# A change to a kernel

A Trainium2 kernel in raw Bass. Each change is traced through the code before it is run; then its result is given, and at the end why.

## The inputs

From the reference program:

~~~python
D_MODEL = 1024
BATCH = 1
SEQ = 512
DEPTH = 1
CHUNK = 64
Q_BLOCK = 128
MEM_TOKENS = 256
D_MIX = D_MODEL
RWKV_HEAD = 64
RWKV_WIDTH = D_MIX // 2
RWKV_HEADS = RWKV_WIDTH // RWKV_HEAD
DECAY_LORA = 64
AAA_LORA = 64
GATE_LORA = 128
RWKV_COLS = 3 * RWKV_WIDTH + DECAY_LORA + AAA_LORA + GATE_LORA
GN_EPS = 64e-5
DIFF_WIDTH = D_MIX - RWKV_WIDTH
DIFF_HEADS = 4
DIFF_VDIM = DIFF_WIDTH // DIFF_HEADS
DIFF_QKDIM = DIFF_VDIM // 2
DIFF_COLS = 3 * DIFF_WIDTH
D_IN_TOTAL = RWKV_COLS + DIFF_COLS
MEM_HEADS = 4
MEM_HEAD_DIM = D_MODEL // MEM_HEADS
D_FF = 4 * D_MODEL
RMS_EPS = 1e-5
NEG_INF = -1e30
DEPTH_2 = 2
HEAD_DIM = 128
EPS = 1e-6
N_HEADS_A = 4
A_WIDTH = N_HEADS_A * HEAD_DIM
IDX_HEADS = 8
IDX_DIM = 64
IDX_TOPK_MAX = 256
N_HEADS_B = 4
GLA_DK = 64
GLA_DV = 128
GLA_GATE_RANK = 16
GLA_TAU = 16.0
B_WIDTH = N_HEADS_B * GLA_DV
N_HEADS_C = 8
C_WIDTH = N_HEADS_C * HEAD_DIM
SB_QBLOCK = 128
ROPE_THETA = 500000.0
ROPE_FRACTION = 4
D_FF_2 = 4 * D_MODEL
def setup_inputs(seed=0):
    out = dict(first_inputs(seed))
    for name, value in second_inputs(seed + 1).items():
        if name != "x":
            out[name + "_2"] = value
    return out
def setup_inputs(seed=0):
    import zlib
    import numpy as np
    out = dict(_drawn_inputs(seed))
    spreads = {}
    factors = {'a0': 2.705,
     'k_k': 2.719,
     'lnx_b': 4.222,
     'norm_mem_w': 6.081,
     'norm_src_w': 4.614,
     'gq_a_2': 8.0,
     'gk_a_2': 8.0,
     'g_gla_2': 6.909,
     'gq_c_2': 8.0,
     'gk_c_2': 8.0}
    for name, (base, spread) in spreads.items():
        noise = np.random.default_rng([zlib.crc32(name.encode()), seed]).standard_normal(out[name].shape)
        drawn = base * np.exp(spread * noise) if base else spread * noise
        out[name] = __import__('jax').numpy.asarray(drawn.astype(out[name].dtype))
    for name, factor in factors.items():
        out[name] = (out[name] * factor).astype(out[name].dtype)
    return out
~~~

## The kernel

This version passes the check below. Parts that the changes do not touch are left out, as marked.

~~~python
from contextlib import ExitStack
import math
import numpy as np
import concourse.bass as bass
from concourse import mybir
F32 = mybir.dt.float32
F32R = mybir.dt.float32r
ACT = mybir.ActivationFunctionType
ALU = mybir.AluOpType
AX = mybir.AxisListType
P = 128
S = 512
KT = 8
# ... lines 14 to 19 left out
STREAM = [("rwkv_lora", 2), ("rwkv_k", 4), ("rwkv_r", 4), ("rwkv_v", 4),
# ... lines 21 to 26 left out
          ("c_in", 24), ("out_c", 8),
          ("up2a", 16), ("down2a", 16), ("up2b", 16), ("down2b", 16)]
UNIT = {}
UNITS = 0
for _name, _n in STREAM:
# ... lines 32 to 42 stand in the diff
    CO[_name] = (N_CONST, _n)
    N_CONST += _n
VECS = [("norm_mix", 8), ("norm_mem", 8), ("norm_src", 8), ("norm_mlp", 8), ("norm_final", 8),
# ... lines 46 to 57 left out
def constants():
# ... lines 59 to 64 left out
    put("ident", np.eye(P))
    put("ones", np.ones((P, P)))
    put("bd_ones", (row // 64 == col // 64) * 1.0)
# ... lines 68 to 107 left out
        self.sems, self.own, self.n, self.latest = sems, own, {}, None
    def inc(self, name=None):
        name = name or self.own
        self.n[name] = self.n.get(name, 0) + 1
        self.latest = (self.sems[name], self.n[name])
        return self.sems[name], 1
def build(nc, x_d, mem_d, w_d, c_d, v_d, out_d, stop=None):
    ctx = ExitStack()
    with ctx:
        def sb(name, shape):
            return ctx.enter_context(nc.sbuf_tensor(name, shape, F32))
# ... lines 119 to 124 left out
        H = sb("H", [P, KT, S])
        HN, (HNR,) = sb_both("HN", [P, KT, S])
        W = sb("W", [P, RING, KT * P])
        WH = ctx.enter_context(nc.sbuf_tensor("WH", [P, 2, KT * P], F32R))
        WL = ctx.enter_context(nc.sbuf_tensor("WL", [P, 2, KT * P], F32R))
        NA = 61
        AR, AR_PARTS = sb_both("AR", [P, NA, S])
        C = sb("C", [P, N_CONST])
# ... lines 133 to 139 stand in the diff
                 "sc_mm", "sc_max", "sc_exp", "prob", "tr_mm", "tr_ev", "pv_mm", "o_ev",
                 "on_sq", "on_mm", "on_rs", "on_out",
                 "ch_in", "ch_tr", "ch_trev", "ch_aq", "ch_aqev", "ch_t0", "ch_t0ev", "lv_x", "lv_xev", "lv_y", "lv_yev",
                 "w1_mm", "w1_ev", "kv_mm", "g_ev", "sa_mm", "sa_ev", "gu_mm", "y_mm", "y_ev",
                 "gn_in", "gn_mm", "gn_c", "gn_sq", "gn_rs", "mix_out",
                 "relu", "mlp_a",
                 "rope_mm", "rope_ev", "iw_tr", "iw_ev", "gate_mm", "gate_in", "gate_ln", "gb_ready", "idx_mm", "idx_r", "idx_acc",
                 "a_sq", "a_mm", "a_rs", "a_sc", "lv_d", "lv_e", "lv_in", "lvl_mm", "lvl_ev", "att",
# ... lines 148 to 153 stand in the diff
            return C[:, o + a:o + (n if b is None else b)]
        def vec(name, a=0, b=None):
            o, n = VO[name]
# ... lines 157 to 159 left out
        flat = AR[:, :, :].rearrange("p a n -> p (a n)")
# ... lines 161 to 163 left out
        SIG, CS, AG, KK, BON, GT = (AR[:, a:a + 4, :] for a in (15, 19, 23, 27, 31, 35))
        TMP = AR[:, 39:41, :]
        DQ, DK, DV = (AR[:, a:a + 4, :] for a in (41, 45, 49))
        SQ, ACC, LN, RS = AR[:, 48:56, :], AR[:, 56, :], AR[:, 57, :], AR[:, 58, :]
        PR1, PR2, PT, OSQ, OLN = AR[:, 53:55, :], AR[:, 55:57, :], AR[:, 57:59, :], AR[:, 59, :], AR[:, 60, :]
        def arr(a, b):
            return AR_PARTS[a // PART][:, a % PART:a % PART + b - a, :]
        MAH, MAL, RL = arr(0, 16), arr(16, 32), AR[:, 59:61, :]
        STEPS = {"diff": [(h, t) for h in range(4) for t in range(TT)],
                 "mem": [(h, t) for h in range(4) for t in range(TT)],
                 "A": [(h, t) for t in range(TT) for h in range(4)],
                 "C": [(h, t) for h in range(8) for t in range(TT)]}
        MAPS = {"diff": 2, "mem": 1, "A": 1, "C": 0}
# ... lines 177 to 194 left out
        def pk(a, n=1, w=None):
            return AR[:, a:a + n, :].rearrange("p a (h n) -> p (a h) n", n=w)
        AQ, BQ = pk(41, 4, 256), pk(45, 4, 256)
        TI, UI, XI = pk(49, 2, 128), pk(51, 2, 128), pk(53, 2, 128)
# ... lines 199 to 203 left out
        mview = AR[:, 0:8, :].rearrange("p a (b m) -> p (a b) m", m=MEM)
        MT, MN = mview[:, 0:8, :], mview[:, 8:16, :]
        MK = AR[:, 8:12, :].rearrange("p a (b m) -> p (a b) m", m=MEM)
# ... lines 207 to 213 stand in the diff
                  "oab": range(18, 26), "mlp1": range(40, 48), "c": range(48, 56), "oc": range(8, 16),
                  "mlp2": range(40, 48)}
        SPLIT_NO = {name: n for n, name in enumerate(SPLITS)}
        def x_full(x, k):
            return MN[:, k, :] if x == "src" else MO[:, k, :] if x == "mo" else CQ[:, k, :] if x == "oc" else HN[:, k, :]
# ... lines 219 to 225 stand in the diff
        GQ, GK, GV, OG = AR[:, 18:20, :], AR[:, 20:22, :], AR[:, 22:26, :], AR[:, 26:30, :]
        SCORE, RLU, T1 = AR[:, 30:34, :], AR[:, 35:37, :], AR[:, 37, :]
        WORK, EQ = AR[:, 35, :], AR[:, 36, :]
        SQA, RA, GB = AR[:, 38:40, :], AR[:, 40:42, :], AR[:, 42:44, :]
        GE = [AR[:, 44:46, :], AR[:, 46:48, :]]
        GQE, GKE, ATT = AR[:, 48:50, :], AR[:, 50:52, :], AR[:, 52:56, :]
        GEB, GED = AR[:, 0:2, :], AR[:, 2:4, :]
        GKT = AR[:, 38:40, :].rearrange("p a (t n) -> p (a t) n", n=256)
        GSH = AR[:, 40:42, :].rearrange("p a (t n) -> p (a t) n", n=256)
        GSQ = AR[:, 44:48, :]
        APR, APT = AR[:, 35:37, :], AR[:, 38:40, :]
# ... lines 237 to 240 left out
        VT = {"diff": 0, "mem": 4, "ab": 12, "c": 20}
# ... lines 242 to 248 left out
        CQ, CK, CV = AR[:, 0:8, :], AR[:, 8:16, :], AR[:, 16:24, :]
        CL, CN, CPR = (AR[:, a:a + 4, :] for a in (24, 28, 32))
        CR, CSQ, CRS = (AR[:, a:a + 2, :] for a in (36, 38, 40))
        CPT = AR[:, 42:46, :]
        C_ROUNDS = range(-4, 19)
        def PT_of(name):
            return {"diff": PT, "mem": MPT, "A": APT}[name]
# ... lines 256 to 264 stand in the diff
                    sp.dma_start(W[:, j, :], w_d[bass.ds(i * RING + j, 1), :, :].rearrange("a p n -> p (a n)"))\
                        .then_inc(slot_loaded[j], 16)
            for k in range(KT):
                sp.wait_ge(sems["norm_h"], RES[None] + k + 1)
                sp.dma_start(out_d[:, k, :], H[:, k, :]).then_inc(sems["stored"], 16)
            sp.wait_ge(sems["stored"], 16 * KT)
        @block.gpsimd
        def _(pool):
            def split_unit(i, j):
                pool.wait_ge(slot_loaded[j % RING], 16 * (BODY // RING * i + (j // RING + 1)))
                if not isinstance(i, int) or j >= 2:
                    pool.wait_ge(sems["w_used"], BODY * i + (j - 1))
                w = W[:, j % RING, :]
                pool.tensor_tensor(WH[:, j % 2, :], w, ones, ALU.mult).then_inc(sems["w_round"], 1)
                pool.wait_ge(sems["w_round"], BODY * i + (j + 1))
                pool.tensor_tensor(WL[:, j % 2, :], w, WH[:, j % 2, :].bitcast(F32), ALU.subtract)\
                    .then_inc(sems["w_split"], 1)
            ones = cst("ones", 0, 1).to_broadcast([P, KT * P])
            pool.wait_ge(sems["c_in"], 16)
# ... lines 284 to 289 left out
        def _(act):
            A = Count(sems, "act_step")
            ends = [0]
            def end_stage():
                ends[0] += 1
                act.drain().then_inc(sems["stage"], 1)
                act.wait_ge(sems["stage"], 3 * ends[0])
            def f(out, in_, func, **k):
                return act.activation(out, in_, func, **k)
            def rstd(n, eps, w=S):
                act.wait_ge(sems["norm_ms"], n + 1)
                f(LN[:, 0:w], PB[4][:, 0:w], ACT.Ln, scale=1.0 / 1024, bias=sc(eps)).then_inc(*A.inc())
                act.wait_ge(*A.latest)
                f(RS[:, 0:w], LN[:, 0:w], ACT.Exp, scale=-0.5).then_inc(*A.inc("norm_rs"))
            def round_x(x, norm=None):
                for k in range(KT):
                    if norm is not None:
                        act.wait_ge(sems["norm_out"], norm * KT + k + 1)
                    f(x_hi(x, k), x_full(x, k), ACT.Copy).then_inc(*A.inc("x_hi"))
# ... lines 309 to 320 stand in the diff
            f(LAME, PB[7][:, 0:2], ACT.Exp).then_inc(*A.inc("lam_exp"))
            round_x("mix", N_MIX)
            for m in range(14):
                used("rwkv_lora", m)
                f(PX[:, m, 1:PW], PB[m % 4][:, :], ACT.Copy).then_inc(*A.inc("ev_act"))
# ... lines 326 to 335 left out
            for p in range(4):
                act.wait_ge(sems["prep_mm"], 8 + p + 1)
                f(GT[:, p, :], PB[4 + p][:, :], ACT.Copy).then_inc(*A.inc("prep_act"))
            for m in range(4):
                used("diff_q", m)
                f(DQ[:, m, :], PB[(14 + m) % 4][:, :], ACT.Copy, scale=0.125).then_inc(*A.inc("ev_act"))
# ... lines 342 to 345 left out
            for p in range(4):
                f(CS[:, p, :], CS[:, p, :], ACT.Exp, scale=-0.5, bias=sc("kkb")).then_inc(*A.inc("kk_rs"))
            for m in range(4):
                used("diff_k", m)
                f(DK[:, m, :], PB[(18 + m) % 4][:, :], ACT.Copy).then_inc(*A.inc("ev_act"))
            for p in range(4):
                act.wait_ge(sems["cs_ready"], p + 1)
                f(SIG[:, p, :], SIG[:, p, :], ACT.Exp, scale=-DEC).then_inc(*A.inc("exp_ready"))
                if p >= 2:
                    act.wait_ge(sems["exp_used"], p - 1)
                f(TMP[:, p % 2, :], CS[:, p, :], ACT.Exp, scale=DEC).then_inc(*A.inc("exp_ready"))
                f(CS[:, p, :], CS[:, p, :], ACT.Exp, scale=-DEC).then_inc(*A.inc("exp_ready"))
            for m in range(5):
                if m < 4:
                    used("diff_v", m)
                    f(DV[:, m, :], PB[(22 + m) % 4][:, :], ACT.Copy).then_inc(*A.inc("vt_ev"))
                if m:
                    act.wait_ge(sems["vt_tr"], VT["diff"] + m)
                    f(DV[:, m - 1, :], PB[4 + (m - 1) % 2][:, :], ACT.Copy).then_inc(*A.inc("ev_act"))
            def tr_evac(name, j, n, bank=0):
# ... lines 366 to 369 left out
                f(PT_of(name)[:, j % 2, 0:n * P], PB[bank][:, 0:n * P], ACT.Copy).then_inc(*A.inc("tr_ev"))
            steps = STEPS["diff"]
            for i in range(len(steps) + PIPE + 2):
# ... lines 373 to 391 left out
                if 0 <= j < len(steps) and steps[j][1] == TT - 1:
# ... lines 393 to 396 left out
                    f(OLN, PB[1][:, :], ACT.Ln, scale=1.0 / P, bias=sc("eps1")).then_inc(*A.inc())
                    act.wait_ge(*A.latest)
                    f(OLN, OLN, ACT.Exp, scale=-0.5).then_inc(*A.inc("on_rs"))
            end_stage()
            for t in range(TT):
                for n, dst in enumerate((TOKA, TOKV, TOKB, TOKK)):
                    act.wait_ge(sems["ch_tr"], 4 * t + n + 1)
                    f(dst, PB[4 + n][:, :].rearrange("p (a n) -> p a n", n=P), ACT.Copy).then_inc(*A.inc("ch_trev"))
                act.wait_ge(sems["w1_mm"], 3 * t + 1)
                f(P1, PB[4][:, :].rearrange("p (a n) -> p a n", n=P), ACT.Copy).then_inc(*A.inc("w1_ev"))
                act.wait_ge(sems["w1_mm"], 3 * t + 2)
                f(TA, PB[5][:, :].rearrange("p (a n) -> p a n", n=P), ACT.Copy).then_inc(*A.inc("w1_ev"))
                act.wait_ge(sems["w1_mm"], 3 * t + 3)
                f(W1, PB[6][:, :].rearrange("p (a n) -> p a n", n=P), ACT.Copy, scale=-1.0).then_inc(*A.inc("w1_ev"))
                act.wait_ge(sems["y_mm"], t + 1)
                f(HN[:, 0:4, tile(t)], PB[7][:, :].rearrange("p (a n) -> p a n", n=P), ACT.Copy).then_inc(*A.inc("y_ev"))
# ... lines 413 to 417 left out
            for p in range(4):
                act.wait_ge(sems["gn_mm"], 4 + p + 1)
                f(SIG[:, p, :], PB[4 + p][:, :], ACT.Ln, scale=1.0 / 64, bias=sc("gn")).then_inc(*A.inc())
            act.wait_ge(*A.latest)
            for p in range(4):
                f(SIG[:, p, :], SIG[:, p, :], ACT.Exp, scale=-0.5).then_inc(*A.inc("gn_rs"))
            end_stage()
            act.dma_start(MT, mem_d).then_inc(sems["mem_in"], 16)
            round_x("out")
            act.preload_act_table_set("natural_log")
            act.wait_ge(sems["mem_in"], 16)
# ... lines 429 to 433 left out
            for k in range(KT):
                act.wait_ge(sems["norm_h"], RES[N_MEM] + k + 1)
                f(SQ[:, k, :], H[:, k, :], ACT.Square).then_inc(*A.inc("norm_sq"))
            rstd(N_MEM, "eps1")
            round_x("mem", N_MEM)
            for m in range(8):
                used("mem_k", m)
                f(MK[:, m, :], PB[m % 4][:, 0:MEM], ACT.Copy).then_inc(*A.inc("ev_act"))
            for m in range(9):
                if m < 8:
                    used("mem_v", m)
                    f(MV[:, :, tile(m)], PB[m % 4][:, 0:MEM].rearrange("p (t n) -> p t n", t=2), ACT.Copy).then_inc(*A.inc("vt_ev"))
                if m:
# ... lines 447 to 455 stand in the diff
                if i < len(steps):
                    act.wait_ge(sems["sc_max"], b + i + 1)
# ... lines 458 to 461 left out
                if 2 <= i < len(steps) + 2:
                    tr_evac("mem", i - 2, 2)
                if i >= PIPE:
                    h, t = steps[i - PIPE]
# ... lines 466 to 471 stand in the diff
            for k in range(KT):
                act.wait_ge(sems["norm_h"], RES[N_MLP] + k + 1)
                f(SQ[:, k, :], H[:, k, :], ACT.Square).then_inc(*A.inc("norm_sq"))
# ... lines 475 to 477 left out
            def mlp(n, nxt, eps):
                for half in range(2):
                    done = 32 * n + 16 * half
                    up = UNIT[f"up{n}{'ab'[half]}"]
                    def hidden_tile(i, j):
                        act.wait_ge(sems["w_used"], i * 4 + (up + j + 1))
# ... lines 484 to 487 left out
                        act.activation(RL[:, j % 2, :], RL[:, j % 2, :], ACT.Square).then_inc(sems["hid_sq"], 1)
                        act.wait_ge(sems["hid_sq"], i * 4 + (done + j + 1))
                        hi = MAH[:, i * 4 + j, :] if isinstance(i, int) else MAH[:, bass.ds(i * 4 + j, 1), :].rearrange("p a n -> p (a n)")
                        act.activation(hi, RL[:, j % 2, :], ACT.Copy).then_inc(sems["hid_hi"], 1)
# ... lines 492 to 499 left out
                for k in range(KT):
                    act.wait_ge(sems["norm_h"], RES[nxt] + k + 1)
                    f(SQ[:, k, :], H[:, k, :], ACT.Square).then_inc(*A.inc("norm_sq"))
# ... lines 503 to 507 left out
            for k in range(KT):
                act.wait_ge(sems["norm_out"], N_FINAL * KT + k + 1)
                f(SQ[:, k, :], H[:, k, :], ACT.Square).then_inc(*A.inc("norm_sq"))
# ... lines 511 to 513 left out
            def ev2(i, out, scale=1.0, func=ACT.Copy):
                act.wait_ge(sems["w_used"], UNIT["i_q"] + i + 1)
                f(out, PB[i % 2][:, :], func, scale=scale).then_inc(*A.inc("ev_act"))
            def head_rstd(j, bank, out, done, nm, nr):
# ... lines 518 to 520 left out
                f(out, PB[bank][:, :], ACT.Ln, scale=1.0 / P, bias=sc("eps2")).then_inc(*A.inc())
                act.wait_ge(*A.latest)
                f(out, out, ACT.Exp, scale=-0.5).then_inc(*A.inc(nr))
            for i in range(30):
# ... lines 525 to 529 left out
                if 19 <= i < 27:
                    last_v = VA[:, i - 19, :] if i < 23 else GV[:, i - 23, :]
                    act.wait_ge(sems["vt_tr"], VT["ab"] + i - 18)
                    f(last_v, PB[2][:, :], ACT.Copy).then_inc(*A.inc("ev_act"))
                if 18 <= i < 26:
                    act.wait_ge(sems["w_used"], UNIT["i_q"] + i + 1)
                    f(dst, PB[i % 2][:, :], ACT.Copy).then_inc(*A.inc("vt_ev"))
# ... lines 537 to 540 left out
                if i == 7:
# ... lines 542 to 545 left out
                    f(GE[1], GE[1], ACT.Exp, scale=-1.0).then_inc(*A.inc())
                    act.wait_ge(*A.latest)
                    f(GE[1], GE[1], ACT.Ln, bias=sc("one")).then_inc(*A.inc("gate_ln"))
                if 7 <= i < 11:
                    for n in range(6 * (i - 7), 6 * (i - 7) + 6):
# ... lines 551 to 554 left out
                        f(RLU[:, n % 2, 0:w], PB[6 + n % 2][:, 0:w], ACT.Relu, scale=0.125).then_inc(*A.inc("idx_r"))
                if 10 <= i < 18:
# ... lines 557 to 559 left out
                    act.wait_ge(sems["ev_act"], EV2 + i + 1)
# ... lines 561 to 629 left out
            for r in C_ROUNDS:
# ... lines 631 to 658 left out
                if r % 2 == 0 and 0 <= hd - 1 < 8:
                    act.wait_ge(sems["vt_tr"], VT["c"] + hd)
                    f(CV[:, hd - 1, :], PB[7][:, :], ACT.Copy).then_inc(*A.inc("ev_act"))
                if r % 2 == 0 and hd < 8:
                    for c, x in enumerate((CQ, CK)):
                        act.wait_ge(sems["w_used"], UNIT["c_in"] + 3 * hd + c + 1)
                        f(x[:, hd, :], PB[2 + c][:, :], ACT.Copy).then_inc(*A.inc("ev_act"))
# ... lines 666 to 669 left out
                if r % 2 and hd < 8:
                    c_rms(0, hd)
                    act.wait_ge(sems["w_used"], UNIT["c_in"] + 3 * hd + 3)
                    f(CV[:, hd, :], PB[2][:, :], ACT.Copy).then_inc(*A.inc("vt_ev"))
                    c_rms(1, hd)
                if r >= 3:
                    h, t = steps[2 * r - 6]
                    act.wait_ge(sems["pv_mm"], b + 2 * r - 4)
                    f(CQ[:, h, t * P:(t + 2) * P], PB[1][:, 0:2 * P], ACT.Copy).then_inc(*A.inc("o_ev"))
# ... lines 679 to 681 left out
            for k in range(KT):
                act.wait_ge(sems["norm_h"], RES[N_FFN1] + k + 1)
                f(SQ[:, k, :], H[:, k, :], ACT.Square).then_inc(*A.inc("norm_sq"))
# ... lines 685 to 689 left out
        def _(dve):
            D = Count(sems, "dve_step")
            ends = [0]
            def end_stage():
                ends[0] += 1
                dve.drain().then_inc(sems["stage"], 1)
                dve.wait_ge(sems["stage"], 3 * ends[0])
            def tt(out, a, b, op):
                return dve.tensor_tensor(out, a, b, op)
# ... lines 699 to 710 left out
            def rest(x, k):
                dve.wait_ge(sems["x_hi"], SPLIT_NO[x] * KT + k + 1)
                tt(x_lo(x, k), x_full(x, k), x_hi(x, k).bitcast(F32), ALU.subtract).then_inc(*D.inc("x_lo"))
# ... lines 714 to 721 left out
            def residual(n, unit, bank, per=1):
                for k in range(KT):
                    dve.wait_ge(sems["w_used"], UNIT[unit] + per * (k + 1))
                    tt(H[:, k, :], H[:, k, :], PB[bank(k)][:, :], ALU.add).then_inc(*D.inc("norm_h"))
# ... lines 726 to 730 left out
            def mlp(n):
                for half in range(2):
                    done = 32 * n + 16 * half
                    with dve.Fori(0, 4) as i:
                        for j in range(4):
                            dve.wait_ge(sems["hid_hi"], i * 4 + (done + j + 1))
                            lo, hi = (a[:, bass.ds(i * 4 + j, 1), :].rearrange("p a n -> p (a n)") for a in (MAL, MAH))
                            tt(lo, RL[:, j % 2, :], hi.bitcast(F32), ALU.subtract).then_inc(sems["mlp_a"], 1)
                    if half == 0:
                        for k in range(KT):
                            dve.wait_ge(sems["w_used"], UNIT[f"down{n}a"] + 2 * (k + 1))
                            tt(H[:, k, :], H[:, k, :], PB[6 + k % 2][:, :], ALU.add).then_inc(*D.inc("half_h"))
                dve.wait_ge(sems["half_h"], KT * (n + 1))
            dve.memset(PX[:, :, 0:1], 0.0).then_inc(*D.inc())
            dve.wait_ge(sems["v_in"], 16)
            dve.wait_ge(sems["c_in"], 16)
            tt(LAMP, vec("lam", 0, 2), vec("lam", 2, 4), ALU.mult).then_inc(*D.inc("lam_in"))
            ts(SUBW, vec("subln"), 0.8, None, ALU.mult).then_inc(*D.inc())
# ... lines 749 to 755 stand in the diff
            dve.wait_ge(*D.latest)
            ts(NLAM, NLAM, 0.2, None, ALU.subtract).then_inc(*D.inc())
            def shift(m, name=None):
                dve.wait_ge(sems["ev_act"], m + 1)
                cur = PX[:, m, 1:PW]
                tt(TMP[:, m % 2, :], PX[:, m, 0:S], cur, ALU.subtract).then_inc(*D.inc())
# ... lines 762 to 785 left out
                ts(CS[:, p, :], PB[4 + p][:, :], 1e-24, KK_SCALE, ALU.max, ALU.mult).then_inc(*D.inc("kkln_in"))
            for p in range(4):
                dve.wait_ge(sems["kk_rs"], p + 1)
# ... lines 789 to 794 stand in the diff
                tt(SIG[:, p, :], CS[:, p, :], SIG[:, p, :], ALU.subtract).then_inc(*D.inc("cs_ready"))
            for p in range(4):
# ... lines 797 to 807 left out
            for i in range(len(steps) + PIPE + 2):
                if i < len(steps):
                    w = (steps[i][1] + 1) * P
                    dve.wait_ge(sems["sc_mm"], i + 1)
                    banks = [PB[4 + 2 * (i % 2)], PB[5 + 2 * (i % 2)]]
                    for pb in banks:
                        tt(pb[:, w - 64:w], pb[:, w - 64:w], cst("chunk_bias"), ALU.add).then_inc(*D.inc())
                    dve.wait_ge(*D.latest)
                    for m, pb in enumerate(banks):
# ... lines 817 to 840 left out
            def four(bank):
                return PB[bank][:, :].rearrange("p (a n) -> p a n", n=P)
            def heads4(x, q):
                return x[:, q::2, :]
# ... lines 845 to 847 left out
            eye = cst("ident").unsqueeze(1).to_broadcast([P, 4, P])
            for t in range(TT):
# ... lines 850 to 858 left out
                for q in range(2):
                    dve.wait_ge(sems["ch_aq"], 10 * t + 8 + q + 1)
                    tt(heads4(TI, q), four(q), pairm, ALU.mult).then_inc(*D.inc("ch_aqev"))
                dve.wait_ge(*D.latest)
                for q in range(2):
                    tt(heads4(TI, q), eye, heads4(TI, q), ALU.subtract).then_inc(*D.inc("ch_t0ev"))
                for q in range(2):
                    tt(heads4(UI, q), AQ[:, q::2, 0:P], pairt, ALU.mult).then_inc(*D.inc())
                dve.wait_ge(*D.latest)
                for q in range(2):
                    tt(heads4(UI, q), eye, heads4(UI, q), ALU.subtract).then_inc(*D.inc("ch_t0ev"))
                for l in range(5):
                    m = cst("low_mask", (l + 1) * P, (l + 2) * P).unsqueeze(1).to_broadcast([P, 4, P])
                    for q in range(2):
# ... lines 873 to 881 stand in the diff
                    g, g1 = GS[c % 3], GS[(c + 1) % 3]
                    tt(TG, g, ECH[:, :, c:c + 1].to_broadcast([P, 4, P]), ALU.mult).then_inc(*D.inc())
                    dve.wait_ge(sems["sa_mm"], c + 1)
                    tt(SA[r], W1[r], four(0)[r], ALU.subtract).then_inc(*D.inc("sa_ev"))
                    dve.wait_ge(sems["gu_mm"], c + 1)
                    tt(g1[0:64, :, 0:64], TG[0:64, :, 0:64], four(1)[0:64, :, 0:64], ALU.add).then_inc(*D.inc())
                    tt(g1[64:128, :, 64:128], TG[64:128, :, 64:128], four(1)[64:128, :, 64:128], ALU.add)\
# ... lines 889 to 906 left out
            dve.wait_ge(sems["mem_in"], 16)
# ... lines 908 to 911 left out
            for i in range(len(steps) + 1):
                if i < len(steps):
                    dve.wait_ge(sems["sc_mm"], BASE["mem"] + i + 1)
                    rd(nmax(i), PB[4 + i % 2][:, 0:MEM], ALU.max, negate=True).then_inc(*D.inc("sc_max"))
                if i:
                    j = i - 1
                    dve.wait_ge(sems["sc_exp"], EXPB["mem"] + j + 1)
# ... lines 919 to 953 left out
            stt(GB, GE[0], 0.0, GE[1], ALU.min, ALU.subtract).then_inc(*D.inc())
# ... lines 955 to 959 left out
            def rel(l, dst):
                s = LEVELS[l]
                g = GB.rearrange("p a (g n) -> p (a g) n", n=2 * s)
                tt(dst.rearrange("p a (g n) -> p (a g) n", n=2 * s), g, g[:, :, s - 1:s].to_broadcast([P, 1024 // (2 * s), 2 * s]),
                   ALU.subtract).then_inc(*D.inc("lv_d"))
# ... lines 965 to 1006 left out
                dve.tensor_tensor_scan(WORK[:, 0:w], cst("ones", 0, 1).to_broadcast([P, w]), EQ[:, 0:w], 0.0, ALU.mult, ALU.add)\
# ... lines 1008 to 1116 left out
                dve.tensor_tensor_scan(rc[:, ::-1], cst("ones", 0, 1).to_broadcast([P, w]), la[:, ::-1], 0.0, ALU.mult, ALU.add)\
# ... lines 1118 to 1128 left out
            for k in range(KT):
                dve.wait_ge(sems["w_used"], UNIT["down2b"] + 2 * (k + 1))
                tt(H[:, k, :], H[:, k, :], PB[6 + k % 2][:, :], ALU.add).then_inc(*D.inc("norm_h"))
        @block.tensor
        def _(pe):
# ... lines 1134 to 1137 left out
            def end_stage():
                ends[0] += 1
                pe.drain().then_inc(sems["stage"], 1)
                pe.wait_ge(sems["stage"], 3 * ends[0])
# ... lines 1142 to 1151 left out
            def weights(u, j):
                pe.wait_ge(sems["w_split"], u + 1)
                return lambda k: (WH[:, j % 2, tile(k)], WL[:, j % 2, tile(k)])
            def first_pair(banks, x, u, width=S):
                for n, b in enumerate(banks):
                    take(b)
                    w = weights(u + n, u + n)
                    for k in range(KT):
                        if n == 0:
                            pe.wait_ge(sems["x_hi"], SPLIT_NO[x] * KT + k + 1)
# ... lines 1162 to 1164 left out
                for n, b in enumerate(banks):
                    for k in range(KT):
                        if n == 0:
                            pe.wait_ge(sems["x_lo"], SPLIT_NO[x] * KT + k + 1)
                        ins = pe.matmul(PB[b][:, 0:width], WH[:, (u + n) % 2, tile(k)], x_lo(x, k)[:, 0:width], start=False, stop=k == KT - 1)
                    ins.then_inc(sems["w_used"], 1)
# ... lines 1171 to 1180 left out
            def project(n, bank0, ev, x, first=True, width=S, banks=4, evbase=0):
                for m in range(n):
                    u = unit[0]
                    b = (bank0 + m) % banks
                    if first and m == 0:
                        first_pair((b, (b + 1) % banks), x, u, width)
                    elif not first or m > 1:
                        take(b)
                        product(PB[b][:, 0:width], weights(u, u), planes_of(x, 0, width)).then_inc(*T.inc("w_used"))
                    unit[0] += 1
                    free[b] = (ev, evbase + m + 1)
            def to_tokens(bank, src, n, ev, tiles=TT):
                pe.wait_ge(sems["vt_ev"], n + 1)
# ... lines 1194 to 1196 left out
                last.then_inc(*T.inc("vt_tr"))
                free[bank] = ("ev_act", ev)
            def norm_sum(n, width=S):
                pe.wait_ge(sems["norm_acc"], n + 1)
                mm(PB[4][:, 0:width], cst("ones"), ACC[:, 0:width]).then_inc(*T.inc("norm_ms"))
                free[4] = ("norm_rs", n + 1)
            pe.wait_ge(sems["c_in"], 16)
            pe.wait_ge(sems["lam_in"], 1)
            mm(PB[7][:, 0:2], cst("ones"), LAMP).then_inc(*T.inc("lam_mm"))
# ... lines 1206 to 1212 left out
            project(14, 0, "ev_act", "mix")
            pe.wait_ge(sems["sig_ready"], 1)
            for p in range(4):
                prep(p, vec("dec_aaa_up", p * P, (p + 1) * P)[0:64], PX[0:64, LORA, 1:PW])
            for p in range(4):
                prep(4 + p, vec("dec_aaa_up", p * P, (p + 1) * P)[64:128], PX[64:128, LORA, 1:PW])
# ... lines 1219 to 1224 stand in the diff
            project(4, 18, "ev_act", "mix", first=False, evbase=18)
            for p in range(4):
                pe.wait_ge(sems["bonus_in"], p + 1)
                prep(16 + p, cst("bd_ones"), BON[:, p, :])
            for m in range(5):
                if m < 4:
                    project(1, 22 + m, "vt_ev", "mix", first=False, evbase=VT["diff"] + m)
# ... lines 1232 to 1234 left out
            for i in range(len(steps) + PIPE + 1):
                j = i - PIPE - 1
                if 0 <= j < len(steps) and steps[j][1] == TT - 1:
# ... lines 1238 to 1240 left out
                    mm(PB[1][:, :], cst("ones"), OSQ).then_inc(*T.inc("on_mm"))
                    free[1] = ("on_rs", h + 1)
                if i < len(steps):
                    h, t = steps[i]
                    w = (t + 1) * P
                    if i == 0:
                        pe.wait_ge(sems["ev_act"], 26)
# ... lines 1248 to 1283 left out
            for t in range(TT):
# ... lines 1285 to 1310 left out
                for l in range(5):
                    for q in range(2):
# ... lines 1313 to 1319 stand in the diff
                            if e == 3:
# ... lines 1321 to 1327 stand in the diff
                                last.then_inc(*T.inc("lv_y"))
                        if l == 0 and q == 0:
                            pe.wait_ge(sems["ch_trev"], 4 * t + 4)
                        for e in range(4):
                            h = 2 * e + q
# ... lines 1333 to 1339 stand in the diff
                        last.then_inc(*T.inc("w1_mm"))
                for h in range(8):
# ... lines 1342 to 1377 left out
            for p in range(4):
                mm(PB[p][:, :], cst("bd_ones"), HN[:, p, :]).then_inc(*T.inc("gn_mm"))
            for p in range(4):
                pe.wait_ge(sems["gn_sq"], p + 1)
                mm(PB[4 + p][:, :], cst("bd_ones"), SIG[:, p, :]).then_inc(*T.inc("gn_mm"))
            end_stage()
            project(4, 0, "norm_h", "out", evbase=RES[N_MEM])
            norm_sum(N_SRC, MEM)
            project(4, 4, "norm_h", "out", first=False, evbase=RES[N_MEM] + 4)
            take(4)
            norm_sum(N_MEM)
            evb = 26
            project(8, 0, "ev_act", "src", width=MEM, evbase=evb)
            for m in range(9):
                if m < 8:
# ... lines 1393 to 1407 stand in the diff
                            last.then_inc(*T.inc("sc_mm"))
                    free[b] = ("sc_exp", EXPB["mem"] + i + 1)
# ... lines 1410 to 1419 left out
                if j >= 0:
# ... lines 1421 to 1424 left out
                    for d in range(2):
                        for k in range(2):
                            last = mm(PB[b][:, tile(d)], MV[:, k, h * MEM + d * P:h * MEM + (d + 1) * P], MPT[:, j % 2, tile(k)], start=k == 0, stop=k == 1)
# ... lines 1428 to 1433 stand in the diff
            take(4)
            end_stage()
            norm_sum(N_MLP)
            def mlp(n, nxt):
                x = f"mlp{n}"
                for half in range(2):
                    done = 32 * n + 16 * half
                    up, down = UNIT[f"up{n}{'ab'[half]}"], UNIT[f"down{n}{'ab'[half]}"]
                    def up_unit(i, j):
# ... lines 1443 to 1451 left out
                        product(PB[j][:, :], w, planes_of(x)).then_inc(sems["w_used"], 1)
# ... lines 1453 to 1457 left out
                    def down_unit(i, m, g):
                        w = weights(i * 4 + (down + 2 * m + g), g)
                        if g == 0 and not isinstance(i, int):
                            if half == 0:
                                pe.wait_ge(sems["half_h"], i * 2 + (KT * n + m - 1))
                            else:
                                pe.wait_ge(sems["norm_h"], i * 2 + (RES[nxt] + m - 1))
                        elif g == 0 and half:
                            pe.wait_ge(sems["half_h"], KT * n + KT - 1 + m)
                        if isinstance(i, int) and m == 0:
                            pe.wait_ge(sems["mlp_a"], done + 8 * (g + 1))
                        product(PB[6 + m][:, :], w, lambda k: (MAH[:, g * KT + k, :], MAL[:, g * KT + k, :]), g == 0, g == 1)\
                            .then_inc(sems["w_used"], 1)
# ... lines 1471 to 1485 left out
            def rope_mm(j):
                if j < 5:
                    pe.wait_ge(sems["ev_act"], EV2 + j + 1)
# ... lines 1489 to 1491 left out
                mm(PB[3][:, :], cst("rope_i" if j < 5 else "rope_a"), rope_plane(j)).then_inc(*T.inc("rope_mm"))
                free[3] = ("rope_ev", j + 1)
            for i in range(30):
# ... lines 1495 to 1500 left out
                if i == 7:
                    pe.wait_ge(sems["ev_act"], EV2 + 6)
# ... lines 1503 to 1521 left out
                if 11 <= i < 19:
# ... lines 1523 to 1525 left out
                    mm(PB[2][:, :], cst("ones"), SQA[:, j % 2, :]).then_inc(*T.inc("a_mm"))
# ... lines 1527 to 1558 left out
                    pe.wait_ge(sems["ev_act"], EV2 + 26)
# ... lines 1560 to 1661 left out
                        pe.wait_ge(sems["ev_act"], EV3 + 3 * h + 3)
# ... lines 1663 to 1766 left out
~~~

## The check

Each version is built for the chip and then run in the instruction-level simulator with its race detector on. The run must end, and the outputs must be finite and agree with the reference within bounds. A version can fail by a data race, a semaphore race, a deadlock, NaN or inf, wrong values, a read of memory that it has not written, or a refusal by the build. The simulator fills memory that was never written with NaN and refuses most reads of bytes that still belong to an earlier tile.

## Change 1, to the kernel above

~~~diff
--- before.py
+++ after.py
@@ -32,11 +32,12 @@
     UNIT[_name] = UNITS
     UNITS += _n
 STREAM_UNITS = -(-UNITS // BODY) * BODY
-CONSTS = [("ident", 128), ("ones", 128), ("bd_ones", 128), ("rope_a", 128), ("rope_i", 128),
+CONSTS = [("ones", 128), ("scalars", 8), ("ident", 128), ("bd_ones", 128), ("rope_a", 128), ("rope_i", 128),
           ("cos_a", 512), ("sin_a", 512), ("cos_i", 512), ("sin_i", 512),
           ("reset64", 512), ("reset128", 512),
           ("bd_strict", 128), ("bd_incl", 128), ("low_mask", 6 * 128), ("gla_mask", 8 * 128),
-          ("chunk_bias", 64), ("strict", 128), ("strict_bias", 128), ("scalars", 8)]
+          ("chunk_bias", 64), ("strict", 128), ("strict_bias", 128)]
+FIRST_CONSTS = 136
 CO = {}
 N_CONST = 0
 for _name, _n in CONSTS:
@@ -133,7 +134,7 @@
         V = sb("V", [P, N_VEC])
         SM = sb("SM", [P, 192])
         PB = [ctx.enter_context(nc.psum_tensor(f"PB{i}", [P, S], F32)) for i in range(8)]
-        names = ["w_used", "w_round", "w_split", "x_hi", "x_lo", "vt_ev", "vt_tr", "hid_sq", "hid_hi", "half_h", "act_step", "dve_step", "pool_step", "stage", "x_in", "mem_in", "c_in", "v_in", "stored",
+        names = ["w_used", "w_round", "w_split", "x_hi", "x_lo", "vt_ev", "vt_tr", "hid_sq", "hid_hi", "half_h", "act_step", "dve_step", "pool_step", "stage", "mem_in", "c_in", "v_in", "stored",
                  "norm_h", "norm_sq", "norm_acc", "norm_ms", "norm_rs", "norm_out",
                  "ev_act", "ev_dve", "lora_in", "kk_sq", "bonus_in", "prep_mm", "prep_act", "prep_dve",
                  "sig_ready", "a_ready", "kkln_in", "kk_rs", "cs_ready", "exp_ready", "exp_used", "lam_in", "lam_mm", "lam_exp",
@@ -148,6 +149,7 @@
                  "g_eb", "g_ed", "gla_out", "g_ede", "ke_in", "ke_tr", "ke_ev", "kv2_mm", "sh_ev", "go_mm", "go_sq", "go_nm", "go_ln", "go_rs", "go_ev",
                  "c_sq", "c_nm", "c_rs", "c_sc", "c_rln", "c_abs", "c_exp", "c_l", "c_nl", "c_la", "c_prob"]
         sems = {n: ctx.enter_context(nc.semaphore(n)) for n in names}
+        x_in = [ctx.enter_context(nc.semaphore(f"x_in{i}")) for i in range(KT // 2)]
         slot_loaded = [ctx.enter_context(nc.semaphore(f"slot_loaded{i}")) for i in range(RING)]
         def cst(name, a=0, b=None):
             o, n = CO[name]
@@ -207,7 +209,7 @@
         MV = AR[:, 12:16, :].rearrange("p (t a) n -> p t (a n)", t=2)
         MNH = arr(36, 40).rearrange("p a (b m) -> p (a b) m", m=MEM)
         MNL = arr(4, 8).rearrange("p a (b m) -> p (a b) m", m=MEM)
-        MQ, MO = AR[:, 16:24, :], AR[:, 24:32, :]
+        MQ, MO = AR[:, 16:24, :], AR[:, 40:48, :]
         MPR, MPT = AR[:, 32:34, :], AR[:, 34:36, :]
         SPLITS = {"mix": [53, 54, 55, 56, 57, 59, 60, 58], "out": range(24, 32), "src": None, "mem": range(24, 32),
                   "mo": range(16, 24), "mlp0": range(40, 48), "ab": [5, 30, 34, 56, 57, 59, 60, 58],
@@ -219,7 +221,7 @@
         def x_hi(x, k):
             return MNH[:, k, :] if x == "src" else arr(SPLITS[x][k], SPLITS[x][k] + 1)[:, 0, :]
         def x_lo(x, k):
-            plane = 24 + k if x == "mo" else k if x == "oc" else None
+            plane = 40 + k if x == "mo" else k if x == "oc" else None
             return MNL[:, k, :] if x == "src" else HNR[:, k, :] if plane is None else arr(plane, plane + 1)[:, 0, :]
         IQ, IK, MISC = AR[:, 0:4, :], AR[:, 4, :], AR[:, 47, :]
         QA, KA, VA = AR[:, 6:10, :], AR[:, 10:14, :], AR[:, 14:18, :]
@@ -256,9 +258,12 @@
         block = ctx.enter_context(nc.Block())
         @block.sync
         def _(sp):
-            sp.dma_start(C[:, :], c_d).then_inc(sems["c_in"], 16)
+            sp.dma_start(C[:, 0:FIRST_CONSTS], c_d[:, 0:FIRST_CONSTS]).then_inc(sems["c_in"], 16)
+            for k in range(0, KT, 2):
+                sp.dma_start(H[:, k:k + 2, :], x_d[:, k:k + 2, :]).then_inc(x_in[k // 2], 16)
             for j in range(RING):
                 sp.dma_start(W[:, j, :], w_d[j, :, :]).then_inc(slot_loaded[j], 16)
+            sp.dma_start(C[:, FIRST_CONSTS:], c_d[:, FIRST_CONSTS:]).then_inc(sems["c_in"], 16)
             with sp.Fori(1, STREAM_UNITS // RING) as i:
                 for j in range(RING):
                     sp.wait_ge(sems["w_split"], i * RING + (j - RING + 1))
@@ -309,12 +314,12 @@
             def used(name, i):
                 act.wait_ge(sems["w_used"], UNIT[name] + i + 1)
             act.preload_act_table_set("natural_log")
-            act.dma_start(H[:, :, :], x_d).then_inc(sems["x_in"], 16)
             act.dma_start(V[:, :], v_d).then_inc(sems["v_in"], 16)
             act.wait_ge(sems["c_in"], 16)
             act.wait_ge(sems["v_in"], 16)
-            act.wait_ge(sems["x_in"], 16)
             for k in range(KT):
+                if k % 2 == 0:
+                    act.wait_ge(x_in[k // 2], 16)
                 f(SQ[:, k, :], H[:, k, :], ACT.Square).then_inc(*A.inc("norm_sq"))
             rstd(N_MIX, "eps1")
             act.wait_ge(sems["lam_mm"], 1)
@@ -447,9 +452,11 @@
                     act.wait_ge(sems["vt_tr"], VT["mem"] + m)
                     f(MV[:, :, tile(m - 1)], PB[5 + (m - 1) % 2][:, 0:MEM].rearrange("p (t n) -> p t n", t=2), ACT.Copy)\
                         .then_inc(*A.inc("ev_act"))
-            for m in range(8):
+            def mem_query(m):
                 used("mem_q", m)
-                f(MQ[:, m, :], PB[m % 4][:, :], ACT.Copy, scale=1.0 / 16).then_inc(*A.inc("ev_act"))
+                f(MQ[:, m, :], PB[6 + m % 2][:, :], ACT.Copy, scale=1.0 / 16).then_inc(*A.inc("ev_act"))
+            mem_query(0)
+            mem_query(1)
             steps = STEPS["mem"]
             b = BASE["mem"]
             for i in range(len(steps) + PIPE):
@@ -466,6 +473,8 @@
                     act.wait_ge(sems["pv_mm"], b + i - PIPE + 1)
                     f(MO[:, 2 * h:2 * h + 2, tile(t)], PB[2 + (i - PIPE) % 2][:, 0:MEM].rearrange("p (j n) -> p j n", j=2), ACT.Copy)\
                         .then_inc(*A.inc("o_ev"))
+                if i % 2 and i < 12:
+                    mem_query(2 + i // 2)
             act.wait_ge(*A.latest)
             round_x("mo")
             act.preload_act_table_set("natural_log")
@@ -749,7 +758,8 @@
             ts(KA1, vec("k_a"), -1.0, 1.0, ALU.mult, ALU.add).then_inc(*D.inc())
             for k in range(KT):
                 add_squares(N_MIX, k)
-            dve.wait_ge(sems["x_in"], 16)
+            for n in range(KT // 2):
+                dve.wait_ge(x_in[n], 16)
             scale_out(N_MIX, lambda k: H[:, k, :], "norm_mix", x="mix")
             dve.wait_ge(sems["lam_exp"], 1)
             tt(NLAM, LAME[:, 1:2], LAME[:, 0:1], ALU.subtract).then_inc(*D.inc())
@@ -789,6 +799,7 @@
                 tt(KK[:, p, :], KK[:, p, :], CS[:, p, :], ALU.mult).then_inc(*D.inc())
                 dve.wait_ge(*D.latest)
                 tt(AG[:, p, :], AG[:, p, :], KK[:, p, :], ALU.mult).then_inc(*D.inc())
+            dve.wait_ge(sems["c_in"], 32)
             for p in range(4):
                 dve.tensor_tensor_scan(CS[:, p, :], cst("reset64"), SIG[:, p, :], 0.0, ALU.mult, ALU.add).then_inc(*D.inc())
                 dve.wait_ge(*D.latest)
@@ -873,9 +884,10 @@
                         dve.wait_ge(sems["lv_x"], 10 * t + 2 * l + q + 1)
                         tt(heads4(XI, q), four(q), m, ALU.mult).then_inc(*D.inc("lv_xev"))
                     for q in range(2):
-                        dve.wait_ge(sems["lv_y"], 20 * t + 4 * l + 2 * q + 1)
-                        tt(heads4(TI, q), heads4(TI, q), four(2 + q), ALU.subtract).then_inc(*D.inc("lv_yev"))
-                        dve.wait_ge(sems["lv_y"], 20 * t + 4 * l + 2 * q + 2)
+                        if l < 4:
+                            dve.wait_ge(sems["lv_y"], 18 * t + 4 * l + 2 * q + 1)
+                            tt(heads4(TI, q), heads4(TI, q), four(2 + q), ALU.subtract).then_inc(*D.inc("lv_yev"))
+                        dve.wait_ge(sems["lv_y"], 18 * t + (4 * l + 2 * q + 2 if l < 4 else 17 + q))
                         tt(heads4(UI, q), heads4(UI, q), four(4 + q), ALU.subtract).then_inc(*D.inc("lv_yev"))
                 for c in (2 * t, 2 * t + 1):
                     r = slice(64 * (c % 2), 64 * (c % 2) + 64)
@@ -1219,6 +1231,7 @@
             for p in range(4):
                 prep(8 + p, vec("g_up", p * P, (p + 1) * P), PX[:, GD, 1:PW])
             project(4, 14, "ev_act", "mix", first=False, evbase=14)
+            pe.wait_ge(sems["c_in"], 32)
             for p in range(4):
                 pe.wait_ge(sems["kk_sq"], p + 1)
                 prep(12 + p, cst("bd_ones"), CS[:, p, :])
@@ -1313,7 +1326,7 @@
                         if l == 0:
                             pe.wait_ge(sems["ch_t0ev"], 4 * t + 4)
                         else:
-                            pe.wait_ge(sems["lv_yev"], 20 * t + 4 * (l - 1) + 2 * q + 2)
+                            pe.wait_ge(sems["lv_yev"], 18 * t + 4 * (l - 1) + 2 * q + 2)
                         for e in range(4):
                             h = 2 * e + q
                             last = mm(bank4(q, e), AQ[:, h, 0:P], TI[:, h, :])
@@ -1321,7 +1334,7 @@
                                 last.then_inc(*T.inc("lv_x"))
                     for q in range(2):
                         pe.wait_ge(sems["lv_xev"], 10 * t + 2 * l + q + 1)
-                        for e in range(4):
+                        for e in range(4 if l < 4 else 0):
                             h = 2 * e + q
                             last = mm(bank4(2 + q, e), UI[:, h, :], XI[:, h, :])
                             if e == 3:
@@ -1333,7 +1346,7 @@
                             last = mm(bank4(4 + q, e), XI[:, h, :], UI[:, h, :])
                             if e == 3:
                                 last.then_inc(*T.inc("lv_y"))
-                pe.wait_ge(sems["lv_yev"], 20 * t + 20)
+                pe.wait_ge(sems["lv_yev"], 18 * t + 18)
                 for h in range(8):
                     last = mm(PB[4][:, h * 64:h * 64 + 64], BQ[:, h, 0:P], TOKV[:, h // 2, 64 * (h % 2):64 * (h % 2) + 64])
                     if h == 7:
@@ -1393,15 +1406,15 @@
                     project(1, m, "vt_ev", "src", first=False, width=MEM, evbase=VT["mem"] + m)
                 if m:
                     to_tokens(5 + (m - 1) % 2, lambda t: MV[:, t, tile(m - 1)], VT["mem"] + m - 1, evb + 8 + m, 2)
-            project(8, 0, "ev_act", "mem", evbase=evb + 16)
+            project(2, 6, "ev_act", "mem", evbase=evb + 16, banks=8)
             steps = STEPS["mem"]
             b0 = BASE["mem"]
-            pe.wait_ge(sems["ev_act"], evb + 24)
             for i in range(len(steps) + PIPE):
                 if i < len(steps):
                     h, t = steps[i]
                     b = 4 + i % 2
                     take(b)
+                    pe.wait_ge(sems["ev_act"], evb + 16 + 2 * h + 2)
                     for j in range(2):
                         last = mm(PB[b][:, 0:MEM], MQ[:, 2 * h + j, tile(t)], MK[:, 2 * h + j, :], start=j == 0, stop=j == 1)
                         if j:
@@ -1428,6 +1441,8 @@
                             if d and k:
                                 last.then_inc(*T.inc("pv_mm"))
                     free[b] = ("o_ev", j + 1)
+                if i % 2 == 0 and i < 12:
+                    project(1, 6 + i // 2 % 2, "ev_act", "mem", first=False, evbase=evb + 18 + i // 2, banks=8)
             pe.wait_ge(sems["o_ev"], 16)
             take(0)
             project(8, 0, "norm_h", "mo", evbase=RES[N_MLP])
~~~

### Trace

1. The hunks, in order.
 - CONSTS is reordered: `ones` (128) and `scalars` (8) come first. `FIRST_CONSTS = 136`.
 - `x_in` leaves `names` and becomes four semaphores.
 - MO, and the low plane of split "mo", move from AR planes 24..31 to 40..47.
 - SP loads C in two pieces, both adding 16 to `c_in`, with four H loads and the RING W loads between them.
 - ACT drops its H load and waits on `x_in[k // 2]`.
 - ACT's mem queries move to banks 6/7 and into the attention loop.
 - DVE waits on the four `x_in`, and on `c_in` 32 before the scan.
 - The last level of the inverse drops TI, so `lv_y` and `lv_yev` go from 20 to 18 per t.
 - PE waits on `c_in` 32 before the `bd_ones` products.
 - PE's mem queries are interleaved with the scores.

2. Constants layout. `CO` is built in list order, so `ones` is columns 0..127 and `scalars` is 128..135. The first piece, `C[:, 0:FIRST_CONSTS]`, holds exactly these. Early readers are pool's `cst("ones", 0, 1)`, ACT's `sc(...)`, PE's `cst("ones")` in `norm_sum` and the lambda product. All lie in the first piece.

3. Is anything from the second piece read too early? DVE's `cst("reset64")` follows its wait for 32, as do `chunk_bias`, `ident` and the masks in program order. PE's `bd_ones` at `prep(12 + p, ...)` follows its wait. The transposes in `to_tokens` come later on PE. The left-out parts of the early DVE and PE code are not judged; the printed readers all follow the wait for 32.

4. H loads. Planes 0-1 go to `x_in[0]`, up to planes 6-7 on `x_in[3]`. ACT waits at k = 0, 2, 4, 6 for 16, and each semaphore has one DMA. DVE waits on all four before `scale_out`. Later writers of H come after these. `x_d[:, k:k + 2, :]` matches H's shape. This place is sound.

5. `c_in`. SP issues `C[:, 0:FIRST_CONSTS]` with +16, then `C[:, FIRST_CONSTS:]` with +16. Between them stand only `dma_start` calls; there is no `wait_ge`. Both can therefore be in flight together. Meanwhile ACT and DVE do `wait_ge(sems["c_in"], 16)`, and pool and PE do the same.
 Can 16 be reached other than by the first DMA alone? The Trainium skill, on why a DMA increments by 16, says each participating engine posts its own +1 as its share lands, the engines finish independently, and two DMAs in flight on one semaphore can satisfy the first wait before the first DMA has fully landed. With 128 partitions k = 16. Suppose 15 engines have finished the first piece and one of them also the second: `c_in` is 16 while one engine's 8 partitions of `ones` and `scalars` are still absent.

6. Does the queue order close this? Both pieces are on SP. The same skill page on DMA says completion is not FIFO per issuing engine, and semaphore writes are ordered only within one SDMA engine. The RING W loads in between make the overlap less likely in time but order nothing across engines. No wait by SP on `c_in` or on a consumer separates them. So the wait for 16 can be met by increments of different DMAs. The wait for 32 is sound, since 32 is the full total. The former code had one DMA on `c_in`. `slot_loaded` differs: its next load of a slot waits on `w_split`. `stored` is waited on only at its total. This is an open semaphore race at the very start.

7. Inverse levels. For l < 4, PE posts `lv_y` per q as TI then UI: 4l + 2q + 1 and + 2. At l = 4, `range(0)` skips TI, so UI posts 17 and 18. DVE waits `17 + q` at l = 4, and `4 * l + 2 * q + 2` below; l = 3, q = 1 gives 16. `lv_yev` counts the same way; PE at l = 4, q = 1 waits for 12 + 4 = 16, and the end waits for 18t + 18. The count is consistent. The printed products after the loop do not read TI, and the left-out ones are not judged.

8. Mem queries on PE. `project(2, 6, ..., banks=8)` uses `first_pair((6, 7))` and records evb+17 and evb+18. In the loop, i = 0, 2, ..., 10 handles m = 2..7 on bank `6 + i // 2 % 2`, which is 6, 7, 6, 7, 6, 7. ACT's `PB[6 + m % 2]` agrees. `evbase=evb + 18 + i // 2` frees at +19..+24, matching ACT's order. `take` protects reuse of each bank.

9. Can this interleaving deadlock? Head 1 starts at i = 4 and needs evb+20, i.e. queries 2 and 3. PE issued them at the ends of i = 0 and 2; ACT evacuates them at the ends of i = 1 and 3. ACT at i = 3 needs the score of step 3, which PE issues before i = 4. Head 2 at i = 8 needs PE's i = 4, 6 and ACT's 5, 7. Head 3 at i = 12 needs PE's 8, 10 and ACT's 9, 11. No cycle appears in the printed lines; the placing of PE's transposes is left out.

10. Memory of the mem stage. `SPLITS["mem"]` stays in planes 24..31 while queries run; MO at 40..47 no longer overwrites it. MQ is 16..23, MPR/MPT 32..35. Low "mo" overlays MO plane by plane, elementwise, after the wait on `x_hi`. "mlp0" high also uses 40..47, but its norm follows all "mo" products through `norm_h`. No overlap is live.

11. Weighing. The sole fault found is `c_in`: two unordered DMAs feed a semaphore on which four engines wait for the intermediate value 16. It is met at the first waits of the kernel. A possible stale read of `ones` is its consequence, but the wait itself is the ambiguous thing a detector would name. The forecast is a semaphore race.

Verdict before the run: it fails with a semaphore race (chance of passing: 24 in 100).

### Result

The version failed with a semaphore race.

~~~text
SemaphoreRace: SP (I-66) increments semaphore 115:c_in from 16 to 32 and is not ordered after Pool (I-132)'s wait for it >= 16, which can be met by SP (I-57) (incremented it to 16) and also by this update: on hardware the wait may pass after either.
~~~

## Trying a fix

Steps 5 and 6 found this fault. Pool (I-132) waits on `c_in` for 16; SP (I-57) is the first piece, SP (I-66) the second, raising 16 to 32 unordered. SP must wait for 16 before issuing the second piece; this needs no new semaphore and keeps every consumer's count.

~~~diff
--- before.py
+++ after.py
@@ -264,4 +264,5 @@
             for j in range(RING):
                 sp.dma_start(W[:, j, :], w_d[j, :, :]).then_inc(slot_loaded[j], 16)
+            sp.wait_ge(sems["c_in"], 16)
             sp.dma_start(C[:, FIRST_CONSTS:], c_d[:, FIRST_CONSTS:]).then_inc(sems["c_in"], 16)
             with sp.Fori(1, STREAM_UNITS // RING) as i:
~~~

SP now issues the second piece only after the full 16 of the first, so its increments are ordered after those that the waits for 16 counted, and 32 still means both pieces. SP waits only on its own first DMA, so no cycle arises, and the H and ring loads are already issued. The risk is a second fault behind the first, in the interleaved mem queries, the shortened inverse or an early constant read in left-out lines; the printed counts agree. Chance of passing: 84 in 100.

The patched version passed the check.

The run confirms that the race on `c_in` is gone, and the check found no second fault behind it; the patched version was not run on a chip. The patch cures the fault. It gives up only the overlap of the two pieces of `C`: the ring loads in the `Fori` already waited on `w_split`, which Pool raises only after its own wait for 16.

## Why change 1 failed

For a wait for at least a count, an increment that the wait did not count, but by which it can also be met, must be ordered after the wait or after the increments that it counted. This is a settled point of the race check; the Trainium skill's DMA page gives the hardware reason, in that a DMA's engines post their +1 separately. Before the change one DMA alone raised `c_in`. A run on hardware could read stale constants: the skill reports stale data observed on trn2 with such sharing. For this kernel that is not run.

The trace in hindsight. The forecast was right. Step 5 decided it, with two loads on `c_in` and waits for the intermediate 16; step 6 rightly denied that SP's queue orders their completion. Recounted, the last-level counts reach 4 × 4 + 2 = 18, and the queries' frees run from evb+17 to evb+24. Steps 3, 7 and 9 left unprinted lines open and said so. The patched version keeps the new layout of the constants and the level and query changes, so its pass settles those points for the check.

To carry over. When one load is split into two DMAs, check whether both raise the same semaphore while some engine waits for the first piece's count alone; unless the second DMA is ordered after that wait, or after the first DMA's full count, each piece needs its own semaphore.
